# Overflow passes of the routed-expert layer: expert scheduling without lookahead and the matching weight-stream order

A Trainium2 kernel in Tile, reviewed for correctness before it was run.

## The reference

~~~python
import jax, jax.numpy as jnp
from jax import lax
import numpy as np
D_MODEL = 1024
BATCH = 1
SEQ = 256
DEPTH = 2
HEAD_DIM = 64
A_HEADS = D_MODEL // HEAD_DIM
A_CONFIGS = ((128, 1), (512, 4), (2048, 16))
N_A_GROUPS = len(A_CONFIGS)
B_Q_HEADS = D_MODEL // HEAD_DIM
B_KV_HEADS = 2
B_GROUP = B_Q_HEADS // B_KV_HEADS
B_WINDOW = 128
BLOCK = 128
D_FF = 2816
N_EXPERTS = 8
TOP_K = 2
D_EXPERT = 3584
PLE_DIM = 256
ROPE_THETA = 10000.0
EPS = 1e-6
NEG_INF = -1e30
N_A_LAYERS = (DEPTH + 1) // 2
N_B_LAYERS = DEPTH // 2
N_DENSE = (DEPTH + 1) // 2
N_MOE = DEPTH // 2
kernel_name = "yoco_dilated_swa_sink_moe_ple"
def _rmsnorm(x, g):
    xf = x.astype(jnp.float32)
    y = xf * lax.rsqrt(jnp.mean(xf * xf, axis=-1, keepdims=True) + EPS)
    return (y * g.astype(jnp.float32)).astype(x.dtype)
def _rope(t, pos):
    half = t.shape[-1] // 2
    inv = 1.0 / (ROPE_THETA ** (jnp.arange(half, dtype=jnp.float32) / half))
    ang = pos[:, None] * inv[None, :]
    cos = jnp.cos(ang)[:, None, :]
    sin = jnp.sin(ang)[:, None, :]
    tf = t.astype(jnp.float32)
    t1, t2 = tf[..., :half], tf[..., half:]
    return jnp.concatenate([t1 * cos - t2 * sin, t2 * cos + t1 * sin], axis=-1).astype(t.dtype)
def _band_keys(t, blk_axis):
    prev = lax.slice_in_dim(t, 0, t.shape[blk_axis] - 1, axis=blk_axis)
    pad = [(0, 0)] * t.ndim
    pad[blk_axis] = (1, 0)
    prev = jnp.pad(prev, pad)
    return jnp.concatenate([prev, t], axis=blk_axis + 1)
def _band_mask(nb, max_dist):
    qi = jnp.arange(BLOCK)[:, None] + BLOCK
    kj = jnp.arange(2 * BLOCK)[None, :]
    rel = qi - kj
    key_idx = jnp.arange(nb)[:, None, None] * BLOCK + kj[None] - BLOCK
    return (rel >= 0)[None] & (rel <= max_dist)[None] & (key_idx >= 0)
def _dilated_group(q, k, v, dil, steps):
    B, S, H, Dh = q.shape
    n = S // dil
    nb = -(-n // BLOCK)
    n_pad = nb * BLOCK
    def to_sub(t):
        t = jnp.moveaxis(t.reshape(B, n, dil, H, Dh), 2, 1)
        t = jnp.pad(t, ((0, 0), (0, 0), (0, n_pad - n), (0, 0), (0, 0)))
        return t.reshape(B, dil, nb, BLOCK, H, Dh)
    def from_sub(t):
        tail = t.shape[4:]
        t = t.reshape((B, dil, n_pad) + tail)[:, :, :n]
        return jnp.moveaxis(t, 1, 2).reshape((B, S) + tail)
    qs = to_sub(q)
    ks = _band_keys(to_sub(k), 2)
    vs = _band_keys(to_sub(v), 2)
    s = jnp.einsum('brnqhd,brnkhd->brnhqk', qs, ks,
                   preferred_element_type=jnp.float32) * (Dh ** -0.5)
    mask = _band_mask(nb, steps)[None, None, :, None]
    s = jnp.where(mask, s, NEG_INF)
    m = jnp.max(s, axis=-1, keepdims=True)
    pexp = jnp.exp(s - m)
    den = jnp.sum(pexp, axis=-1)
    o = jnp.einsum('brnhqk,brnkhd->brnqhd', pexp, vs.astype(jnp.float32))
    den_t = jnp.swapaxes(den, -1, -2)
    o = o / den_t[..., None]
    lse = jnp.swapaxes(m[..., 0] + jnp.log(den), -1, -2)
    return from_sub(o), from_sub(lse)
def _dilated_mixer(h, w_qkv, w_o, pos):
    B, S, _ = h.shape
    qkv = (h @ w_qkv).reshape(B, S, N_A_GROUPS, 3, A_HEADS, HEAD_DIM)
    outs, lses = [], []
    for g, (win, dil) in enumerate(A_CONFIGS):
        q = _rope(qkv[:, :, g, 0], pos)
        k = _rope(qkv[:, :, g, 1], pos)
        o, lse = _dilated_group(q, k, qkv[:, :, g, 2], dil, win // dil)
        outs.append(o)
        lses.append(lse)
    wts = jax.nn.softmax(jnp.stack(lses), axis=0)
    o = jnp.sum(wts[..., None] * jnp.stack(outs), axis=0)
    return o.reshape(B, S, A_HEADS * HEAD_DIM).astype(h.dtype) @ w_o
def _shared_kv(x, g, w_kv, pos):
    B, S, _ = x.shape
    kv = (_rmsnorm(x, g) @ w_kv).reshape(B, S, 2, B_KV_HEADS, HEAD_DIM)
    return _rope(kv[:, :, 0], pos), kv[:, :, 1]
def _swa_sink_mixer(h, k, v, w_q, sinks, w_o, pos):
    B, S, _ = h.shape
    nb = S // BLOCK
    q = _rope((h @ w_q).reshape(B, S, B_Q_HEADS, HEAD_DIM), pos)
    qb = q.reshape(B, nb, BLOCK, B_KV_HEADS, B_GROUP, HEAD_DIM)
    kb = _band_keys(k.reshape(B, nb, BLOCK, B_KV_HEADS, HEAD_DIM), 1)
    vb = _band_keys(v.reshape(B, nb, BLOCK, B_KV_HEADS, HEAD_DIM), 1)
    s = jnp.einsum('bnqhgd,bnkhd->bnhgqk', qb, kb,
                   preferred_element_type=jnp.float32) * (HEAD_DIM ** -0.5)
    mask = _band_mask(nb, B_WINDOW - 1)[None, :, None, None]
    s = jnp.where(mask, s, NEG_INF)
    sink = sinks.astype(jnp.float32).reshape(1, 1, B_KV_HEADS, B_GROUP, 1, 1)
    m = jnp.maximum(jnp.max(s, axis=-1, keepdims=True), sink)
    pexp = jnp.exp(s - m)
    den = jnp.sum(pexp, axis=-1, keepdims=True) + jnp.exp(sink - m)
    o = jnp.einsum('bnhgqk,bnkhd->bnqhgd', pexp / den, vb.astype(jnp.float32))
    return o.reshape(B, S, B_Q_HEADS * HEAD_DIM).astype(h.dtype) @ w_o
def _swiglu(h, w1, w3, w2):
    return (jax.nn.silu(h @ w1) * (h @ w3)) @ w2
def _moe(h, w_router, w1, w3, w2):
    logits = (h @ w_router).astype(jnp.float32)
    top_v, top_i = lax.top_k(logits, TOP_K)
    wts = jax.nn.softmax(top_v, axis=-1)
    gates = jnp.einsum('bske,bsk->bse',
                       jax.nn.one_hot(top_i, N_EXPERTS, dtype=jnp.float32), wts).astype(h.dtype)
    y = jnp.zeros_like(h)
    for e in range(N_EXPERTS):
        y = y + gates[..., e:e + 1] * _swiglu(h, w1[e], w3[e], w2[e])
    return y
def setup_inputs(seed: int = 0) -> dict:
    key = jax.random.key(seed)
    ks = iter(jax.random.split(key, 32))
    f32 = jnp.float32
    def w(shape, fan_in):
        return jax.random.normal(next(ks), shape, f32) * (fan_in ** -0.5)
    def gain(shape):
        return 1.0 + 0.05 * jax.random.normal(next(ks), shape, f32)
    qkv_cols = N_A_GROUPS * 3 * A_HEADS * HEAD_DIM
    return {
        "x": jax.random.normal(next(ks), (BATCH, SEQ, D_MODEL), f32),
        "p": jax.random.normal(next(ks), (DEPTH, BATCH, SEQ, PLE_DIM), f32),
        "attn_norm": gain((DEPTH, D_MODEL)),
        "ffn_norm": gain((DEPTH, D_MODEL)),
        "a_w_qkv": w((N_A_LAYERS, D_MODEL, qkv_cols), D_MODEL),
        "a_w_o": w((N_A_LAYERS, A_HEADS * HEAD_DIM, D_MODEL), A_HEADS * HEAD_DIM),
        "kv_norm": gain((D_MODEL,)),
        "kv_w": w((D_MODEL, 2 * B_KV_HEADS * HEAD_DIM), D_MODEL),
        "b_w_q": w((N_B_LAYERS, D_MODEL, B_Q_HEADS * HEAD_DIM), D_MODEL),
        "b_sinks": jax.random.normal(next(ks), (N_B_LAYERS, B_Q_HEADS), f32),
        "b_w_o": w((N_B_LAYERS, B_Q_HEADS * HEAD_DIM, D_MODEL), B_Q_HEADS * HEAD_DIM),
        "dense_w1": w((N_DENSE, D_MODEL, D_FF), D_MODEL),
        "dense_w3": w((N_DENSE, D_MODEL, D_FF), D_MODEL),
        "dense_w2": w((N_DENSE, D_FF, D_MODEL), D_FF),
        "moe_router": w((N_MOE, D_MODEL, N_EXPERTS), D_MODEL),
        "moe_w1": w((N_MOE, N_EXPERTS, D_MODEL, D_EXPERT), D_MODEL),
        "moe_w3": w((N_MOE, N_EXPERTS, D_MODEL, D_EXPERT), D_MODEL),
        "moe_w2": w((N_MOE, N_EXPERTS, D_EXPERT, D_MODEL), D_EXPERT),
        "ple_norm": gain((DEPTH, D_MODEL)),
        "ple_w_gate": w((DEPTH, D_MODEL, D_MODEL), D_MODEL),
        "ple_w_proj": w((DEPTH, PLE_DIM, D_MODEL), PLE_DIM),
        "final_norm": gain((D_MODEL,)),
    }
def reference(x, p, attn_norm, ffn_norm, a_w_qkv, a_w_o, kv_norm, kv_w, b_w_q, b_sinks,
              b_w_o, dense_w1, dense_w3, dense_w2, moe_router, moe_w1, moe_w3, moe_w2,
              ple_norm, ple_w_gate, ple_w_proj, final_norm):
    S = x.shape[1]
    pos = jnp.arange(S, dtype=jnp.float32)
    k_shared = v_shared = None
    for i in range(DEPTH):
        h = _rmsnorm(x, attn_norm[i])
        if i < N_A_LAYERS:
            x = x + _dilated_mixer(h, a_w_qkv[i], a_w_o[i], pos)
        else:
            j = i - N_A_LAYERS
            if j == 0:
                k_shared, v_shared = _shared_kv(x, kv_norm, kv_w, pos)
                h = _rmsnorm(x, attn_norm[i])
            x = x + _swa_sink_mixer(h, k_shared, v_shared, b_w_q[j], b_sinks[j], b_w_o[j], pos)
        h = _rmsnorm(x, ffn_norm[i])
        if i % 2 == 0:
            x = x + _swiglu(h, dense_w1[i // 2], dense_w3[i // 2], dense_w2[i // 2])
        else:
            x = x + _moe(h, moe_router[i // 2], moe_w1[i // 2], moe_w3[i // 2], moe_w2[i // 2])
        gate = jax.nn.sigmoid(_rmsnorm(x, ple_norm[i]) @ ple_w_gate[i])
        x = x + (p[i].astype(x.dtype) @ ple_w_proj[i]) * gate
    return _rmsnorm(x, final_norm)
_drawn_inputs = setup_inputs
def setup_inputs(seed=0):
    import zlib
    import numpy as np
    out = dict(_drawn_inputs(seed))
    spreads = {}
    factors = {'kv_norm': 2.892, 'b_sinks': 2.8, 'ple_norm': 2.959}
    for name, (base, spread) in spreads.items():
        noise = np.random.default_rng([zlib.crc32(name.encode()), seed]).standard_normal(out[name].shape)
        drawn = base * np.exp(spread * noise) if base else spread * noise
        out[name] = __import__('jax').numpy.asarray(drawn.astype(out[name].dtype))
    for name, factor in factors.items():
        out[name] = (out[name] * factor).astype(out[name].dtype)
    return out
~~~

## The kernel before

This version deadlocked:

~~~text
DeadlockException: Deadlock detected!
Tile xb_9916 (needed by I-9932, InstActivation from kernel.py::100) is waiting for a slot of tag 'xb' (without tag= or offset=, a tile's tag is its name) of pool 'sel_1' (bufs=1); all of that tag's slots are held by xb_9381.
Tile raw_9967 (needed by I-9968, InstDMACopy from kernel.py::168) is waiting for a slot of tag 'raw' (without tag= or offset=, a tile's tag is its name) of pool 'raw_1' (bufs=2); all of that tag's slots are held by raw_9919, raw_9921.
Tile scr_9940 (needed by I-9941, InstMatmult from kernel.py::264) is waiting for a slot of tag 'scr' (without tag= or offset=, a tile's tag is its name) of pool 'psS_1' (bufs=2); all of that tag's slots are held by scr_9923, scr_9933.
If the tiles on a line above must be live at the same time, raise bufs= for their tag or give some of them another tag.
  line 1246, in kernel: with tile.TileContext(nc) as tc:
~~~

Parts that the change does not touch are left out, as marked.

~~~python
from contextlib import ExitStack
from heapq import heappop, heappush
import numpy as np
import concourse.bass as bass
import concourse.tile as tile
from concourse import mybir
from concourse._compat import with_exitstack
F32 = mybir.dt.float32
F32R = mybir.dt.float32r
BF16 = mybir.dt.bfloat16
I32 = mybir.dt.int32
AF = mybir.ActivationFunctionType
OP = mybir.AluOpType
AX = mybir.AxisListType
PSUM = bass.MemoryType.PSUM
D = 1024
S = 256
NB = 2
DC = 8
HD = 64
EPS = 1e-6
NEG = -1e30
FD = 2816
FE = 3584
NE = 8
CAP = 96
NG = CAP // 32
BIG = 512.0
NRAW = 5
NMA = 2
NMB = 10
PLE_AT = 2
GY = 300.0
WARM = {(1, 1): 3}
WARM2 = 1
NHL = 3
AHEAD = ((1500, 2), (4000, 2), (4000, 2), (3000, 2), (2500, 2), (0, 4), (2500, 2), (3000, 4))
class Flow:
# ... lines 39 to 48 left out
    def due(self, *aps):
        t = 0.0
        for ap in aps:
            a, b = self.span(ap)
            for (lo, hi), v in self.ready.get(ap.tensor.name, {}).items():
                if lo < b and a < hi:
                    t = max(t, v)
        return t
    def put(self, ap, t):
        a, b = self.span(ap)
        old = self.ready.get(ap.tensor.name, {})
        self.ready[ap.tensor.name] = {k: v for k, v in old.items() if k[0] < a or b < k[1]}
        self.ready[ap.tensor.name][a, b] = t
    def run(self, engine, ns, aps):
# ... lines 63 to 66 left out
    def run_pe(self, ns, aps, due=None):
        self.now = max(self.now, self.due(*aps[1:]) if due is None else due) + ns
        self.put(aps[0], self.now + 190.0)
    def spawn(self, gen, t=0.0):
# ... lines 71 to 81 left out
    def upto(self, t):
        while self.heap and self.heap[0][0] <= max(self.now, t):
            self.step()
    def until(self, cond):
        while not cond():
            self.step()
    def drain(self):
        while self.heap:
            self.step()
# ... lines 91 to 110 left out
class Stream:
# ... lines 112 to 134 left out
    def due(self, lo, c):
        ts = self.times[lo.tensor.name]
        return ts[c * len(ts) // lo.shape[1]]
    def add(self, src, gain=None):
        self.specs.append((src, gain))
    def more(self, pool, n, tag, after, until=1 << 30):
        self.pools.append((pool, n, tag, until, [after] * n))
    def buffer(self, i):
        pool, n, tag, _, turns = min((p for p in self.pools if i < p[3]), key=lambda p: p[4][-p[1]])
        turns.append(i)
        return pool.tile([128, self.width], F32, name=tag, tag=tag), turns[-1 - n]
    def more_split(self, pool, n, until=1 << 30):
        self.hls.append((pool, n, until, [-1] * n))
    def skip_raw(self):
        while self.conv < len(self.specs) and isinstance(self.specs[self.conv][1], str):
            self.conv += 1
    def split_buffer(self, i):
        return min((p for p in self.hls if i < p[2]), key=lambda p: p[3][-p[1]])
    def room(self, low):
        if self.part is not None:
            return True
        self.skip_raw()
        if self.conv == len(self.specs):
            return False
        _, n, _, turns = self.split_buffer(self.conv)
        return turns[-n] < low
    def load(self, upto):
        dma = self.nc.sync.dma_start
        while self.loaded < min(upto, len(self.specs)):
            src, gain = self.specs[self.loaded]
            t, before = self.buffer(self.loaded)
            c, n = src.shape[1], int(np.prod(src.shape[2:]))
            if len(src.shape) == 3:
                dma(t[:, :c * n].rearrange("p (c n) -> p c n", c=c), src)
            else:
# ... lines 170 to 177 left out
    def ahead_raw(self, low):
        for i in range(low):
            self.done.setdefault(i, self.flow.now)
        while self.loaded < len(self.specs):
            _, n, _, _, turns = min((p for p in self.pools if self.loaded < p[3]), key=lambda p: p[4][-p[1]])
            if turns[-n] >= low:
                break
            self.load(self.loaded + 1)
    def next_raw(self, held=0):
# ... lines 187 to 193 left out
        if self.conv < self.loaded:
            self.flow.start(self.ahead(self.loaded, i - held))
        return t[:, :c * n].rearrange("p (c n) -> p c n", c=c)
    def piece(self):
        self.skip_raw()
        i = self.conv
        if self.part is None:
# ... lines 201 to 205 left out
            hi, lo = (pool.tile([128, self.width], F32R, name=k, tag=k) for k in ("whi", "wlo"))
            self.part = [t, hi, lo, c, n, 0, self.pieces if gain is None else c, gain]
        t, hi, lo, c, n, j, k, gain = self.part
        m = c * n
        q = slice(m * j // k, m * (j + 1) // k)
        if gain is None:
            self.act.activation(hi[:, q], t[:, q], AF.Copy)
            self.vec.tensor_tensor(lo[:, q], t[:, q], hi[:, q].bitcast(F32), op=OP.subtract)
# ... lines 214 to 219 left out
        if j + 1 == k:
# ... lines 221 to 225 left out
            self.done[i] = self.flow.due(lo)
    def ahead(self, upto, low):
        f = self.flow
        yield f.now + 1.0
        while self.conv < upto and self.room(low):
            t = max(f.queue.get("act", 0.0), f.queue.get("vec", 0.0))
            if t > f.now + self.slack:
# ... lines 233 to 240 left out
    def next(self, held=0):
# ... lines 242 to 245 left out
        if self.look:
            self.flow.start(self.ahead(i + 1 + self.look, i - held))
        return self.ready.pop(i)
class Parts:
    def __init__(self, tiles, need=None):
        self.h, self.l = tiles
        self.need = need or (lambda c: None)
@with_exitstack
def trunk(ctx, tc, x, p, attn_norm, ffn_norm, a_w_qkv, a_w_o, kv_norm, kv_w, b_w_q, b_sinks,
          b_w_o, dense_w1, dense_w3, dense_w2, moe_router, moe_w1, moe_w3, moe_w2,
          ple_norm, ple_w_gate, ple_w_proj, final_norm, masks, rope, mats, lessm, out):
    nc = tc.nc
    ctx.enter_context(tc.manual_schedule())
# ... lines 259 to 269 left out
    def pool(name, bufs, stack=ctx, **kw):
        return stack.enter_context(tc.tile_pool(name=name, bufs=bufs, reuse_waits="tile", **kw))
# ... lines 272 to 281 left out
    st = Stream(nc, scal, vec, flow, rawp, 3, 2048)
    gcol = consts.tile([128, 6, DC], F32, name="gcol")
    def rows(w, r0, nr, c0, ncol):
        return w[r0:r0 + nr, c0:c0 + ncol].rearrange("(c p) n -> p c n", p=128)
    def add_square(s, w, gain=None):
        for k in range(2):
            for n in range(2):
                s.add(rows(w, 512 * k, 512, 512 * n, 512), None if gain is None else gain[:, 4 * k:4 * k + 4])
    def add_ffn(s, seq):
        prev = None
        for item in list(seq) + [None]:
            if item is not None:
                w1, w3, w2, f0, fn = item
                nr = s.width * 128 // fn
                for w in (w1, w3):
                    for r in range(0, D, nr):
                        s.add(rows(w, r, nr, f0, fn))
            if prev is not None:
                pw, p0, pn = prev
                nr = s.width * 128 // D
                for r in range(0, pn, nr):
                    s.add(rows(pw, p0 + r, nr, 0, D))
            if item is not None:
                prev = (w2, f0, fn)
    def add_moe(s, es, at=None, extra=None):
        prev = None
        where = 0
        for j, item in enumerate([(e, f0, fn) for e in es for f0, fn in moe_chunks] + [None]):
            if item is not None:
                e, f0, fn = item
                nr = s.width * 128 // fn
                for r in range(0, D, nr):
                    for w in (moe_w1, moe_w3):
                        s.add(rows(w[0, e], r, nr, f0, fn), "raw")
            if j == at:
                s.add(extra, "raw")
                where = len(s.specs)
            if prev is not None:
                e, f0, fn = prev
                for r in range(0, fn, s.width * 128 // D):
                    s.add(rows(moe_w2[0, e], f0 + r, s.width * 128 // D, 0, D), "raw")
            prev = item
        return where
    dense_chunks = [(0, 256)] + [(256 + 512 * i, 512) for i in range(5)]
    moe_chunks = [(0, 1024), (1024, 1024), (2048, 1024), (3072, 512)]
    def dense_seq():
        return [(dense_w1[0], dense_w3[0], dense_w2[0], f0, fn) for f0, fn in dense_chunks]
    wq = a_w_qkv[0].rearrange("(c p) (g t h n) -> p c g t h n", p=128, g=3, t=3, h=8)
    for hp in range(8):
        for g in range(3):
            for h in range(2):
                st.add(wq[:, 4 * h:4 * h + 4, g, :, hp, :])
    add_square(st, a_w_o[0])
    add_ffn(st, dense_seq())
    st.add(rows(ple_w_proj[0], 0, 256, 0, D))
    add_square(st, ple_w_gate[0], gcol[:, 2, :])
    st.add(rows(kv_w, 0, 1024, 0, 256), gcol[:, 3, :])
    for j in range(4):
        st.add(rows(b_w_q[0], 0, 1024, 256 * j, 256), gcol[:, 4, :])
    add_square(st, b_w_o[0])
    moe0 = len(st.specs)
    moe_cut = add_moe(st, range(NE), (NE - 1) * len(moe_chunks) + PLE_AT, rows(ple_w_proj[1], 0, 256, 0, D))
    add_square(st, ple_w_gate[1], gcol[:, 5, :])
    xt = [consts.tile([128, D], F32, name=f"x{tb}") for tb in range(NB)]
    ident = consts.tile([128, 128], F32, name="ident")
    for tb in range(NB):
        nc.sync.dma_start(xt[tb], x[0, 128 * tb:128 * (tb + 1), :])
        flow.put(xt[tb], (4100.0, 7300.0)[tb])
        if tb == 0:
            nc.scalar.dma_start(ident, mats[0])
            st.load(1)
    junk = consts.tile([128, 512], BF16, name="junk")
    neghalf = consts.tile([128, 1], F32, name="neghalf")
    vec.memset(neghalf, -0.5)
    nc.scalar.activation(junk[:, 0:1], neghalf, AF.Copy)
    ropet = consts.tile([128, NB, 2, HD], F32, name="ropet")
    def acc():
        return psA.tile([128, 512], F32, name="acc", tag="acc")
    def scr():
        return psB.tile([128, 512], F32, name="scr", tag="scr")
    def bcast(v, n, pl, name, **kw):
        t = pl.tile([128, n], F32, name=name, **kw)
        nc.sync.dma_start(t, bass.AP(tensor=v.tensor, offset=v.offset, ap=[[0, 128], [1, n]]))
        return t
    def gain(i, v):
        (nc.sync if i else nc.gpsimd).dma_start(gcol[:, i, :], v.rearrange("(c p) -> p c", p=128))
# ... lines 368 to 377 left out
    def hl_tiles(pl, shape, name, **kw):
        return tuple(pl.tile(shape, F32R, name=name + s, tag=name + s, **kw) for s in "hl")
# ... lines 380 to 388 left out
    def prod(dst, xs, c0, w, n0, n, start, stop, a=0, b=None):
        wh, wl = w
        k = wh.shape[1]
        for c in range(a, b or k):
            xs.need(c0 + c)
            due = max(flow.due(xs.h[:, c0 + c, :], xs.l[:, c0 + c, :]), st.due(wl, c))
            flow.upto(due)
            mm(dst, xs.h[:, c0 + c, :], wh[:, c, n0:n0 + n], due, start=start and c == 0, stop=False)
            mm(dst, xs.h[:, c0 + c, :], wl[:, c, n0:n0 + n], due, start=False, stop=False)
            mm(dst, xs.l[:, c0 + c, :], wh[:, c, n0:n0 + n], due, start=False, stop=stop and c == k - 1)
    class Norm:
        def __init__(self, gain=None, div=1, after=None):
# ... lines 401 to 407 left out
        def half(self, tb, n):
            if n == 0:
                self.ss[tb] = small.tile([128, 8], F32, name="ss", tag="ss")
# ... lines 411 to 415 left out
        def factor(self, tb):
# ... lines 417 to 419 left out
            nc.gpsimd.tensor_tensor(r, ms, neghalf, op=OP.pow)
            if self.after is not None:
                self.after(tb, r)
        def run(self, tb, n):
            yield flow.due(xt[tb][:, half(n)])
            hi, lo = self.dst[tb]
            if self.gain is None:
                turn(xt[tb][:, half(n)], self.dst[tb], 4 * n, 4)
            else:
# ... lines 429 to 440 left out
        def get(self, tb):
# ... lines 442 to 444 left out
            return Parts(self.dst[tb], need)
    def square(get, done, late=False, fine=False):
        cuts = [[(0, 512), (512, 512)]] * NB
        if fine:
            cuts = [cuts[0], [(0, 512), (512, 256), (768, 256)]]
        accs = [[scr() if tb == 1 and (late and c0 or c0 > 512) else acc() for c0, _ in cuts[tb]] for tb in range(NB)]
        for k in range(2):
            w = []
            for tb in range(NB):
                for a, b in [(0, 3), (3, 4)] if late and (k, tb) == (1, 0) else [(0, 4)]:
                    for (c0, cn), ps in zip(cuts[tb], accs[tb]):
                        n = c0 // 512
                        if len(w) == n:
                            w.append(st.next(len(w)))
                        prod(ps[:, :cn], get(tb), 4 * k, w[n], c0 % 512, cn, k == 0, k == 1 and b == 4, a, b)
                        if k == 1 and b == 4:
                            done(tb, slice(c0, c0 + cn), ps[:, :cn])
    def adder(nxt):
        def done(tb, cols, ps):
            v = xt[tb][:, cols]
            vec.tensor_tensor(v, v, ps, op=OP.add)
            nxt.half(tb, cols.start // 512)
        return done
    gst = ExitStack()
# ... lines 469 to 475 left out
    rtab = [consts.tile([128, 2, HD], F32, name=f"rtab{tb}") for tb in range(NB)]
# ... lines 477 to 489 left out
    def scores(S_h, qT, kT):
        for q, k in ((slice(0, 128), slice(0, 128)), (slice(128, 256), slice(0, 256))):
            for i in range(2):
                r = slice(64 * i, 64 * (i + 1))
                mm(S_h[i][:, q.start:q.start + k.stop], qT[r, q], kT[r, k], start=True, stop=True)
    def masked(Sm, mx, S_ps, m):
        for tb, (a, b) in enumerate(((0, 128), (128, 384))):
            vec.tensor_tensor_reduce(Sm[tb], S_ps[:, a:b], m[:, a:b], 1.0, -3e38, OP.add, OP.max, mx[tb])
    def turn_p(blks):
        t = scr()
        for b, blk in enumerate(blks):
            tr(t[:, 128 * b:128 * (b + 1)], blk)
        s = aw.tile([128, 384], F32, name="PT", tag="PT", bufs=4)
        act(s, t[:, :384], AF.Copy)
        return s
    def pv(o_ps, pts, V, first, last):
        for i in range(2):
            mm(o_ps[64 * i:64 * (i + 1), 0:256], V(i, 0), pts[i][:, 0:256], start=first, stop=False,
               skip_group_check=True)
        for i in range(2):
            mm(o_ps[64 * i:64 * (i + 1), 128:256], V(i, 1), pts[i][:, 256:384], start=False, stop=last,
               skip_group_check=True)
    def store_oT(oT, o_ps, hp):
        split(*[(oT[tb].h[:, hp, :], oT[tb].l[:, hp, :], o_ps[:, 128 * tb:128 * (tb + 1)]) for tb in range(NB)])
# ... lines 514 to 517 left out
    mask = mk.tile([128, 3, 384], F32, name="mask")
# ... lines 519 to 552 left out
    def unit(hp, g, P, pj):
        flow.until(lambda: turned[0] == 3 * hp + g)
        v = aw.tile([128, 2, 128], F32, name="v", tag="v", bufs=6)
        P.V.append(v)
        qks = []
        for tb in range(NB):
            qk = aw.tile([128, 256], F32, name="qk", tag="qk")
            tmp = aw.tile([128, 256], F32, name="tmp", tag="tmp", bufs=1)
# ... lines 561 to 571 left out
        qkS = aw.tile([128, 512], F32, name="qkS", tag="qkS")
# ... lines 573 to 581 left out
    for hp in range(8):
        P = Pair()
        P.V = []
        P.Sm = [(aw.tile([128, 3, 128], F32, name="SmA", tag=f"SmA{i}"),
                 aw.tile([128, 3, 256], F32, name="SmB", tag=f"SmB{i}")) for i in range(2)]
        P.stat = small.tile([128, 32], F32, name="stat", tag="stat")
        P.mx = P.stat[:, 0:12].rearrange("p (i t g) -> p i t g", i=2, t=2)
        for g in range(3):
# ... lines 590 to 592 left out
            for h, tb in ((0, 0), (0, 1), (1, 0), (1, 1)):
                xs = n_a0.get(tb)
                if h not in w:
                    w[h] = st.next()
                prod(pj[tb][:, :384], xs, 4 * h, w[h], 0, 384, h == 0, h == 1)
                if h == 1:
                    d = next(u)
            flow.spawn(u, d)
            if hp == 0 and g == 0:
                nc.sync.dma_start(mask, masks[:, 0:3, :])
    n_f0 = Norm(gain(1, ffn_norm[0]))
    square(lambda tb: oT[tb], adder(n_f0), True)
    at0.close()
    st.phase(1)
    def ffn_tail(ps, fn, pl, r, res):
        ss = []
        for tb, (h1, h3) in enumerate(ps):
            s = pl.tile([128, 512], F32, name="sil", tag=f"sil{tb}")
            if r is None:
                act(s[:, :fn], h1[:, :fn], AF.Silu)
                vec.tensor_tensor(s[:, :fn], s[:, :fn], h3[:, :fn], op=OP.mult)
# ... lines 614 to 616 left out
            ss.append(s)
        for tb, s in enumerate(ss):
            yield flow.due(s)
            dst = hl_tiles(pl, [128, 4, 128], f"hT{tb}")
            turn(s, dst, 0, fn // 128)
            res.append(Parts(dst))
    def ffn_h(get, nt, fn, pl, r, res):
        h1 = [scr() for _ in range(nt)]
        h3 = [scr() for _ in range(nt)]
# ... lines 626 to 657 left out
    def ple_load(pl, i):
        pts = []
        for tb in range(NB):
            pt = pl.tile([128, 256], F32, name=f"pt{i}{tb}")
# ... lines 662 to 671 left out
    def ple_proj(ppp, pTs):
        pps = []
        w = st.next()
        for tb in range(NB):
            pp = ppp.tile([128, D], F32, name="pp", tag=f"pp{tb}", bufs=1)
# ... lines 677 to 682 left out
    def gated(pl, pps, nrm, nxt):
        def done(tb, cols, ps):
            g = pl.tile([128, 512], F32, name="gate", tag="gate", bufs=2)[:, :cols.stop - cols.start]
# ... lines 686 to 694 left out
    tri = rt.tile([128, 128], F32, name="tri")
    ones = rt.tile([128, 128], F32, name="ones")
    iota = rt.tile([128, 128], F32, name="iota")
    less = rt.tile([128, 64], F32, name="less")
    rw = rt.tile([128, DC, NE], F32, name="rw")
# ... lines 700 to 703 left out
    mask1 = mk1.tile([128, 384], F32, name="mask1")
# ... lines 705 to 709 left out
    kT1 = mk1.tile([128, 2, 256], F32, name="kT1")
# ... lines 711 to 730 left out
    if True:
        aw = pool("aw1", 2, l1s)
        V = mk1.tile([128, 2, 128], F32, name="V1")
        kv_ready = set()
        def kv_tail(ps):
            ts = []
            for tb in range(NB):
                kr = aw.tile([128, 128], F32, name="kr", tag=f"SmA{tb}", bufs=3)
                tmp = aw.tile([128, 256], F32, name="tmp", tag="tmp", bufs=1)
                do_rope(kr, ps[tb][:, 0:128], tb, 2, tmp[:, :128])
                act(V[:, tb, :], ps[tb][:, 128:256], AF.Copy, scale=n_l1.r[tb])
                kd = aw.tile([128, 256], F32, name="kd", tag=f"SmB{tb}", bufs=3).rearrange("p (h t d) -> p h t d", h=2, t=2)
# ... lines 743 to 756 left out
        def pair1(hp, qS):
            kvh = hp // 4
            while len(running) == 3:
                yield flow.now + 300.0
            running.add(hp)
            Sm = [(aw.tile([128, 128], F32, name="SmA", tag=f"SmA{i}", bufs=3),
                   aw.tile([128, 256], F32, name="SmB", tag=f"SmB{i}", bufs=3)) for i in range(2)]
            stat = small.tile([128, 32], F32, name="stat", tag="stat")
# ... lines 765 to 788 left out
            o_ps = acc()
            pv(o_ps, pts, lambda i, kb: V[:, kb, 64 * kvh:64 * (kvh + 1)], True, True)
            running.remove(hp)
            if not oT:
                oT.extend(Parts(hl_tiles(xtpool, [128, DC, 128], f"xT{tb}"), need_o) for tb in range(NB))
            store_oT(oT, o_ps, hp)
            o_ready.add(hp)
        def quad(j, ps):
            flow.until(lambda: turned[0] == 24 + j)
            qks = []
            for tb in range(NB):
                qk = aw.tile([128, 256], F32, name="qk", tag="qk")
                tmp = aw.tile([128, 256], F32, name="tmp", tag="tmp", bufs=1)
# ... lines 802 to 805 left out
            yield flow.due(*qks)
            while 0 not in kv_ready:
                yield flow.now + 500.0
            qT = scr()
# ... lines 810 to 813 left out
            qS = aw.tile([128, 512], F32, name="qS", tag="qS")
# ... lines 815 to 823 left out
        for j in range(4):
            pq = [acc() for tb in range(NB)]
            u = quad(j, pq)
            for tb in range(NB):
                if j == 0:
                    xs = n_l1.get(tb)
                    wkv = wkv or st.next()
                    prod(pkv[tb][:, :256], xs, 0, wkv, 0, 256, True, True)
                    d = next(kt)
                    if tb == 1:
                        flow.spawn(kt, d)
                xs = n_l1.get(tb)
                if tb == 0:
                    w = st.next(1 if j == 0 else 0)
                prod(pq[tb][:, :256], xs, 0, w, 0, 256, True, True)
                d = next(u)
            flow.spawn(u, d)
        lg = rt.tile([128, NB, NE], F32, name="lg")
        d4 = rt.tile([128, NB, NE, NE], F32, name="d4")
        a4 = rt.tile([128, NB, NE, NE], F32, name="a4")
        rank = rt.tile([128, NB, NE], F32, name="rank")
        sel = rt.tile([128, NB, NE], F32, name="sel")
        posm = rt.tile([128, NB, NE], F32, name="posm")
        gates = rt.tile([128, NB, NE], F32, name="gates")
        rstat = rt.tile([128, 8], F32, name="rstat")
        cnt = rt.tile([128, 8], I32, name="cnt")
        g16 = "p t e -> p (t e)"
        f64 = "p e j -> p (e j)"
        def warm(n):
            t = scr()
            v = n_f1.h0[0]
            for _ in range(n):
                mm(t, v[:, :128], v, start=True, stop=True)
        class TokenNorm(Norm):
            def __init__(self, g):
# ... lines 859 to 862 left out
                self.xn = [xnp.tile([128, D], F32, name=f"xn{tb}") for tb in range(NB)]
            def half(self, tb, n):
                if n == 0:
                    self.ss[tb] = small.tile([128, 8], F32, name="ss", tag="ss")
                    self.r[tb] = self.ss[tb][:, 3:4]
                flow.start(self.run(tb, n))
            def run(self, tb, n):
                h = htok.tile([128, 512], F32, name="h", tag="h")
                vec.tensor_tensor(h, xt[tb][:, half(n)], self.gain[:, half(n)], op=OP.mult)
                yield flow.due(h)
                if self.logits is None:
                    self.logits = acc()
                t = transposes(h, 4)
                hT = htpool.tile([128, 512], F32, name="hT", tag="hT")
# ... lines 877 to 881 left out
                for c in range(4):
                    mm(self.logits[:, NE * tb:NE * (tb + 1)], hT[:, 128 * c:128 * (c + 1)], rw[:, 4 * n + c, :],
                       start=n == 0 and c == 0, stop=n == 1 and c == 3, skip_group_check=True)
                if (tb, n) in WARM:
                    warm(WARM[tb, n])
                if n == 0:
                    self.h0[tb] = h
                else:
                    r = self.r[tb]
                    vec.tensor_copy(lg[:, tb], self.logits[:, NE * tb:NE * (tb + 1)])
                    vec.tensor_tensor(d4[:, tb], lg[:, tb, None, :].to_broadcast([128, NE, NE]),
                                      lg[:, tb, :, None].to_broadcast([128, NE, NE]), op=OP.subtract)
                    a = a4[:, tb].rearrange(f64)
                    d = d4[:, tb].rearrange(f64)
# ... lines 896 to 907 left out
        def last(tb, cols, ps):
            nonlocal htok
            if htok is None:
                l1s.close()
                htok = pool("htok", 4, gst, side="right")
            if (tb, cols.start) == (1, 512):
                st.phase(5)
            add1(tb, cols, ps)
        square(lambda tb: oT[tb], last, True)
    early.close()
    selp = pool("sel", 2)
    st.more(pool("mwa", NMA), NMA, "mwa", moe0 - 2)
    mws = ExitStack()
    st.more(pool("mwb", NMB, mws), NMB, "mwb", moe0 - 2, moe_cut)
    psH = psY = moep = None
    def mm32(bank, j, xs, w, start, stop):
# ... lines 924 to 926 left out
    class Expert:
        def __init__(self, e):
            self.e = e
            self.P = selp.tile([128, NB, CAP], F32, name="P", tag="P")
            self.PT = selp.tile([128, NB, 128], F32R, name="PT", tag="PT")
            self.x = selp.tile([128, DC, CAP], F32, name="xb", tag="xb")
# ... lines 933 to 951 left out
        def combine(self, Y, nxt):
            y = [moep.tile([128, 512], F32, name="ysum", tag=f"y{n}", bufs=1) for n in range(2)]
            hi, lo = (moep.tile([128, D], F32R, name=k, tag=k, bufs=1) for k in ("yh", "yl"))
            for n in range(2):
                act(y[n][:CAP], Y[n][:CAP], AF.Copy)
            for n in range(2):
                for g, (bank, j) in enumerate((((1, 3), (2, 2), (2, 3)), ((0, 3), (2, 0), (2, 1)))[n]):
                    v = y[n][32 * g:32 * (g + 1)]
                    vec.tensor_tensor(v, v, Y[bank][32 * j:32 * (j + 1)], op=OP.add)
# ... lines 961 to 963 left out
            for tb in range(NB):
                for n in range(2):
                    t = scr()
                    mm(t, self.PT[:CAP, tb, :], hi[:CAP, half(n)], start=True, stop=False)
                    mm(t, self.PT[:CAP, tb, :], lo[:CAP, half(n)], start=False, stop=True)
                    v = xt[tb][:, half(n)]
                    vec.scalar_tensor_tensor(v, t, gates[:, tb, self.e:self.e + 1], v, op0=OP.mult, op1=OP.add)
                    if nxt is not None:
                        nxt(tb, n)
                    else:
                        yield flow.now + 900.0
    def hidden(E, fn, res):
        H = [psH.tile([128, 512], F32, name=f"H{i}", tag=f"H{i}") for i in range(3)]
        n = fn // 2
        kc = st.width // fn
        for k0 in range(0, DC, kc):
            w = [st.next_raw(i) for i in range(2)]
            for c in range(kc):
# ... lines 982 to 991 left out
                for i in range(2):
                    for g in (1, 2):
                        mm32(H[2], 2 * i + g - 1, x[g], b[i], **go)
        flow.start(hidden_tail(H, n, res))
    def hidden_tail(H, n, res):
        sa = moep.tile([128, 512], F32, name="sa", tag="sa", bufs=1)
        sb = moep.tile([128, 512], F32, name="sb", tag="sb", bufs=1)
# ... lines 999 to 1003 left out
        for v, m in ((sa, 128), (sb, 64)):
# ... lines 1005 to 1009 left out
            hT = moep.tile([128, 512], F32, name="hT", tag=f"hT{m}")
            (act if m == 128 else vec.tensor_copy)(*[hT[:, :m * n // 128], t[:, :m * n // 128]] + [AF.Copy] * (m == 128))
            out.append(hT[:, :m * n // 128].rearrange("p (i m) -> p i m", m=m))
        res.append(out)
    def output(Y, res, fn, first, last):
        flow.until(lambda: res)
        ha, hb = res[0]
        m = fn // 256
        nb = st.width // D
        for i in range(2 * m):
            if i % nb == 0:
                w = st.next_raw()
            x = [ha[:, i, 32 * g:32 * (g + 1)] for g in range(NG)] if i < m else \
                [ha[:, i - m, 96:128]] + [hb[:, i - m, 32 * g:32 * (g + 1)] for g in range(2)]
            a, b = (w[:, i % nb, half(n)] for n in range(2))
            flow.upto(max(flow.due(x[0]), flow.due(x[2]), flow.due(a)))
            go = dict(start=first and i < 2, stop=last and i >= 2 * m - 2)
            if i % 2 == 0:
                for g in range(NG):
                    mm32(Y[0], g, x[g], a, **go)
                mm32(Y[0], 3, x[0], b, **go)
                for g in (1, 2):
                    mm32(Y[2], g - 1, x[g], b, **go)
            else:
                for g in (1, 2):
                    mm32(Y[2], g + 1, x[g], a, **go)
                for g in range(NG):
                    mm32(Y[1], g, x[g], b, **go)
                mm32(Y[1], 3, x[0], a, **go)
    def experts(which, first=None, nxt=None, then={}):
        E = {} if first is None else {first.e: first}
        nf = len(moe_chunks)
        def begin(e):
            if e not in E:
                E[e] = Expert(e)
            flow.spawn(E[e].gather())
        def products(e, res, f, Y):
            output(Y, res, moe_chunks[f][1], f == 0, f == nf - 1)
            if f == nf - 1:
                flow.start(E[e].combine(Y, nxt if e == which[-1] else None))
        prev = None
        for e in which:
            if e == which[0] and first is None:
                begin(e)
            Y = [psY.tile([128, 512], F32, name=f"Y{i}", tag=f"Y{i}") for i in range(3)]
            for f, (f0, fn) in enumerate(moe_chunks):
                res = []
                hidden(E[e], fn, res)
                if (e, f) in then:
                    then[e, f]()
                if f == nf - 2 and e != which[-1]:
                    begin(e + 1)
                if prev is not None:
                    products(*prev)
                prev = (e, res, f, Y)
        products(*prev)
        flow.drain()
    def route():
        while 0 not in n_f1.chosen:
            yield flow.now + 100.0
        yield flow.due(sel)
        ps = acc()
        mm(ps[:, 0:8], tri, sel[:, 0], start=True, stop=False, skip_group_check=True)
        mm(ps[:, 8:16], ones, sel[:, 0], start=False, stop=False, skip_group_check=True)
        mm(ps[:, 16:24], ones, sel[:, 0], start=False, stop=False, skip_group_check=True)
        while 1 not in n_f1.chosen:
            yield flow.now + 100.0
        yield flow.due(sel)
        mm(ps[:, 8:16], tri, sel[:, 1], start=False, stop=False, skip_group_check=True)
        mm(ps[:, 16:24], ones, sel[:, 1], start=False, stop=True, skip_group_check=True)
        vec.scalar_tensor_tensor(posm.rearrange(g16), sel.rearrange(g16), -BIG, ps[:, 0:16], op0=OP.mult, op1=OP.add)
        if WARM2:
            warm(WARM2)
        first.append(Expert(0))
        vec.tensor_reduce(rstat[:, 0:1], ps[:, 16:24], axis=AX.X, op=OP.max)
        yield from first[0].gather()
        vec.tensor_copy(cnt[:, 0:1], rstat[:, 0:1])
        for tb in range(NB):
            vec.tensor_scalar(lg[:, tb], lg[:, tb], n_f1.r[tb], None, op0=OP.mult)
        vec.tensor_reduce(rstat[:, 1:3], lg, axis=AX.X, op=OP.max)
        vec.tensor_tensor(gates, lg, rstat[:, 1:3][:, :, None].to_broadcast([128, NB, NE]), op=OP.subtract)
        act(gates, gates, AF.Exp)
        yield flow.due(gates)
        vec.tensor_tensor(gates, gates, sel, op=OP.mult)
        vec.tensor_reduce(rstat[:, 3:5], gates, axis=AX.X, op=OP.add)
        vec.reciprocal(rstat[:, 5:7], rstat[:, 3:5])
        vec.tensor_tensor(gates, gates, rstat[:, 5:7][:, :, None].to_broadcast([128, NB, NE]), op=OP.mult)
    def expert_pools(sb, ps, k):
        nonlocal moep, psH, psY, psB
        moep = pool(f"moe{k}", 2, sb, side="right")
        psH = pool(f"psH{k}", 1, ps, space=PSUM)
        psY = pool(f"psY{k}", 1, ps, space=PSUM)
        psB = pool(f"psS{k}", 2, ps, space=PSUM)
    first = []
    st.ahead_raw(st.used)
    moes = ExitStack()
    flow.start(route())
    flow.until(lambda: first and len(first[0].ready) == 2)
    gst.close()
    banks.close()
    expert_pools(moes, banks, 1)
    experts(range(0, 4), first=first[0])
    most = nc.values_load(cnt[0:1, 0:1], min_val=0, max_val=S,
                          skip_runtime_bounds_check_because="a count of at most 256 tokens")
    st.ahead_raw(st.used)
    main = st
    moes.close()
    banks.close()
    def beyond(i):
        nonlocal st, selp
        sel1 = selp
        with ExitStack() as es:
            selp = pool(f"sel_{i}", 1, es, side="right")
            expert_pools(es, es, f"_{i}")
            st = Stream(nc, scal, vec, flow, pool(f"raw_{i}", 2, es, side="right"), 0, 1024, 2)
            add_moe(st, range(NE))
            vec.tensor_scalar(posm.rearrange(g16), posm.rearrange(g16), -float(CAP * i), None, op0=OP.add)
            experts(range(NE))
            vec.tensor_scalar(posm.rearrange(g16), posm.rearrange(g16), float(CAP * i), None, op0=OP.add)
        st = main
        selp = sel1
    with tc.If(most > CAP):
        beyond(1)
        with tc.If(most > 2 * CAP):
            beyond(2)
    ppp = pool("ppp", 1, side="right")
    expert_pools(moes, banks, 3)
    n_p1 = Norm(div=2)
    pT1 = []
    pps1 = []
    def load_p1():
        t = ppp.tile([128, 512], F32, name="p1")
        for tb in range(NB):
            nc.gpsimd.dma_start(t[:, 256 * tb:256 * (tb + 1)], p[1, 0, 128 * tb:128 * (tb + 1), :])
        flow.put(t, flow.now + 4000.0)
        def run():
            yield flow.due(t)
            ps = transposes(t, 4)
            v = ppp.tile([128, 2 * NB, 128], F32, name="pT1")
            act(flat(v), ps, AF.Copy)
            pT1.append(v)
        flow.start(run())
    def proj_p1():
# ... lines 1153 to 1155 left out
        for tb in range(NB):
            pp = ppp.tile([128, D], F32, name="pp", tag=f"pp{tb}")
# ... lines 1158 to 1167 left out
        st.phase(6)
    experts(range(4, NE), nxt=n_p1.half, then={(NE - 1, PLE_AT - 1): load_p1, (NE - 1, PLE_AT): proj_p1})
    st.phase(7)
    moes.close()
# ... lines 1172 to 1178 left out
    def finish(tb, cols):
        if cols.start == 0:
            fin.append((small.tile([128, 8], F32, name="ss", tag="ss"), plw.tile([128, D], F32, name="h", tag=f"h{tb}")))
        flow.start(finish_run(tb, cols, *fin[tb]))
    def finish_run(tb, cols, ss, h):
# ... lines 1184 to 1201 left out
        for n in range(2):
            nc.sync.dma_start(out[0, 128 * tb:128 * (tb + 1), half(n)], h[:, half(n)])
    square(n_p1.get, gated(plw, pps1, n_p1, finish), fine=True)
    flow.drain()
    tl.close()
    banks.close()
def _constants():
# ... lines 1209 to 1225 left out
    mats = np.stack([np.eye(128), (i[:, None] < i[None, :]) * 1.0, np.ones((128, 128)),
                     np.tile(i[None, :] - BIG, (128, 1))]).astype(np.float32)
    e = np.arange(NE)
    lessm = np.tile((e[None, :] < e[:, None]).reshape(1, -1), (128, 1)).astype(np.float32)
    return dict(masks=masks, rope=rope, mats=mats, lessm=lessm)
_INS = ["x", "p", "attn_norm", "ffn_norm", "a_w_qkv", "a_w_o", "kv_norm", "kv_w", "b_w_q", "b_sinks",
        "b_w_o", "dense_w1", "dense_w3", "dense_w2", "moe_router", "moe_w1", "moe_w3", "moe_w2",
        "ple_norm", "ple_w_gate", "ple_w_proj", "final_norm"]
def kernel(**inputs):
    import concourse.bacc as bacc
    from concourse.bass_utils import run_bass_kernel_spmd
    nc = bacc.Bacc("TRN2", target_bir_lowering=False, num_devices=1)
    arrays = {}
    for name in _INS:
# ... lines 1240 to 1242 left out
    args = [nc.dram_tensor(n, a.shape, mybir.dt.from_np(a.dtype), kind="ExternalInput").ap()
            for n, a in arrays.items()]
    out = nc.dram_tensor("out", (1, S, D), F32, kind="ExternalOutput").ap()
# ... lines 1246 to 1249 left out
~~~

## The change

The overflow passes run the eight experts again for tokens beyond the first 96 slots, using small pools: one slot per selection tile and two weight buffers. The change adds an `ahead=False` mode to `experts`. In that mode each expert is gathered, computed chunk by chunk and combined before the next one begins. The weight stream for these passes is rebuilt one chunk at a time, so each chunk's `w2` blocks directly follow its `w1`/`w3` blocks. The main path keeps its software-pipelined order.

~~~diff
--- before.py
+++ after.py
@@ -302,12 +302,12 @@
                 for r in range(0, pn, nr):
                     s.add(rows(pw, p0 + r, nr, 0, D))
             if item is not None:
                 prev = (w2, f0, fn)
-    def add_moe(s, es, at=None, extra=None):
+    def add_moe(s, seq, at=None, extra=None):
         prev = None
         where = 0
-        for j, item in enumerate([(e, f0, fn) for e in es for f0, fn in moe_chunks] + [None]):
+        for j, item in enumerate(list(seq) + [None]):
             if item is not None:
                 e, f0, fn = item
                 nr = s.width * 128 // fn
                 for r in range(0, D, nr):
@@ -323,8 +323,10 @@
             prev = item
         return where
     dense_chunks = [(0, 256)] + [(256 + 512 * i, 512) for i in range(5)]
     moe_chunks = [(0, 1024), (1024, 1024), (2048, 1024), (3072, 512)]
+    def moe_seq(es):
+        return [(e, f0, fn) for e in es for f0, fn in moe_chunks]
     def dense_seq():
         return [(dense_w1[0], dense_w3[0], dense_w2[0], f0, fn) for f0, fn in dense_chunks]
     wq = a_w_qkv[0].rearrange("(c p) (g t h n) -> p c g t h n", p=128, g=3, t=3, h=8)
     for hp in range(8):
@@ -339,9 +341,9 @@
     for j in range(4):
         st.add(rows(b_w_q[0], 0, 1024, 256 * j, 256), gcol[:, 4, :])
     add_square(st, b_w_o[0])
     moe0 = len(st.specs)
-    moe_cut = add_moe(st, range(NE), (NE - 1) * len(moe_chunks) + PLE_AT, rows(ple_w_proj[1], 0, 256, 0, D))
+    moe_cut = add_moe(st, moe_seq(range(NE)), (NE - 1) * len(moe_chunks) + PLE_AT, rows(ple_w_proj[1], 0, 256, 0, D))
     add_square(st, ple_w_gate[1], gcol[:, 5, :])
     xt = [consts.tile([128, D], F32, name=f"x{tb}") for tb in range(NB)]
     ident = consts.tile([128, 128], F32, name="ident")
     for tb in range(NB):
@@ -1035,9 +1037,9 @@
                     mm32(Y[2], g + 1, x[g], a, **go)
                 for g in range(NG):
                     mm32(Y[1], g, x[g], b, **go)
                 mm32(Y[1], 3, x[0], a, **go)
-    def experts(which, first=None, nxt=None, then={}):
+    def experts(which, first=None, nxt=None, then={}, ahead=True):
         E = {} if first is None else {first.e: first}
         nf = len(moe_chunks)
         def begin(e):
             if e not in E:
@@ -1048,22 +1050,28 @@
             if f == nf - 1:
                 flow.start(E[e].combine(Y, nxt if e == which[-1] else None))
         prev = None
         for e in which:
-            if e == which[0] and first is None:
+            if e == which[0] and first is None or not ahead:
                 begin(e)
             Y = [psY.tile([128, 512], F32, name=f"Y{i}", tag=f"Y{i}") for i in range(3)]
             for f, (f0, fn) in enumerate(moe_chunks):
                 res = []
                 hidden(E[e], fn, res)
                 if (e, f) in then:
                     then[e, f]()
+                if not ahead:
+                    products(e, res, f, Y)
+                    continue
                 if f == nf - 2 and e != which[-1]:
                     begin(e + 1)
                 if prev is not None:
                     products(*prev)
                 prev = (e, res, f, Y)
-        products(*prev)
+            if not ahead:
+                flow.drain()
+        if ahead:
+            products(*prev)
         flow.drain()
     def route():
         while 0 not in n_f1.chosen:
             yield flow.now + 100.0
@@ -1121,11 +1129,12 @@
         with ExitStack() as es:
             selp = pool(f"sel_{i}", 1, es, side="right")
             expert_pools(es, es, f"_{i}")
             st = Stream(nc, scal, vec, flow, pool(f"raw_{i}", 2, es, side="right"), 0, 1024, 2)
-            add_moe(st, range(NE))
+            for item in moe_seq(range(NE)):
+                add_moe(st, [item])
             vec.tensor_scalar(posm.rearrange(g16), posm.rearrange(g16), -float(CAP * i), None, op0=OP.add)
-            experts(range(NE))
+            experts(range(NE), ahead=False)
             vec.tensor_scalar(posm.rearrange(g16), posm.rearrange(g16), float(CAP * i), None, op0=OP.add)
         st = main
         selp = sel1
     with tc.If(most > CAP):
~~~

## The check

The check is the build for the chip, then a run in the instruction-level simulator with its race detector on. The run must end, and the outputs must be finite and agree with the reference within bounds. The ways it can end:

A. it passes
B. a data race: two accesses to the same memory (SBUF, PSUM or DRAM) that nothing orders, a PSUM bank conflict among them
C. a semaphore race: a wait that different increments can meet, or an increment or clear that is not ordered with a wait and can change what the wait sees
D. deadlock or hang: instructions wait on each other for ever, whether the build finds the cycle, the simulator stops, or the run times out
E. NaN or inf turns up in an output or on the way
F. wrong values: finite, but they differ from the reference by more than the check allows
G. a read of memory that was never written or still holds another tile's data, or an access out of bounds
H. the build refuses the kernel: no space, an operand or instruction that the hardware rules do not allow, or a check of the builder such as low-precision accumulation
I. the chip stops the program with an error

## The review, before the run

**Old cycle.** `begin(e + 1)` ran at `f == nf - 2`, so ACT was asked to write the next `xb` while `hidden(E[e], ...)` of the last chunk still had to read the current one. `sel_1` has one slot. ACT stalled there, the `psS_1` slots were not drained, PE stalled, and the `raw_1` loads stalled behind PE. `PT` had the same weakness, because `combine` reads it last.

**Selection tiles now.** `begin(e)` is called once per trip through `or not ahead`, and for `which[0]` it still runs only once. The last readers of `xb` are the four `hidden` calls. The last reader of `PT` is `combine`, which the last `products` starts and `flow.drain()` finishes. All readers are therefore emitted before expert e+1 first writes `P`, `PT` or `xb`, so one slot suffices.

**Weight order.** `add_moe(st, [item])` emits the interleaved `w1`/`w3` blocks, then the `None` trip emits `w2`.
- For fn=1024 and width 1024, `nr` is 128, giving 8 pairs and then 8 `w2` blocks. `hidden` takes 8 pairs (`kc` = 1). `output` takes 2m = 8 blocks (`nb` = 1).
- For fn=512, `nr` is 256, giving 4 pairs and 4 `w2` blocks. `hidden` takes 4 pairs (`kc` = 2) and `output` takes 4 blocks.
- Consumption is `hidden(f)` then `products(f)`, so both order and counts match.

**Raw slots.** A pair needs two tiles at once and there are two buffers. `ahead_raw` stops at `turns[-n] >= low`, so a load only replaces a tile whose matmuls are already emitted. DMA order equals PE order, so no cycle forms.

**PSUM.** `psH` 3, `psY` 3 and `psS` 2 make exactly 8 banks.
- `output` begins with `flow.until(lambda: res)`, so `hidden_tail` has emitted its work and the H banks can be reused by the next chunk.
- Y is read by `combine` before the next expert's first write.
- Start flags depend on `f == 0` and `i < 2`, as before. Chunks of one expert still accumulate in order, and `hidden` writes other banks between them.
- `scr` has two slots. Less work is interleaved than in the main path, which already got past scheduling for experts 0 to 3 with the same count.

**SBUF working tiles.** `sa`, `sb`, `yh`, `yl` and `ysum` have one slot each. Only one `hidden_tail` and one `combine` are alive at a time, so each old reader precedes the new writer.

**Main path.** `moe_seq(range(NE))` yields the old list, so `at`, `where` and `moe_cut` keep their values. `ahead=True` preserves every old branch, including the final `products(*prev)`. `moe_seq` is defined before its first use, and `moe_chunks` exists by then.

**Numerics.** Selected tokens hold position − 512. Subtracting 96 or 192 shifts the next range onto the iota values, and earlier tokens fall below −512. Unselected tokens stay far above the range, which ends at −417 for 96 slots. The values are small integers, so adding the shift back is exact. No product or sum within an expert changes order.

**Conditional block.** `beyond(2)` is opened after the pools of `beyond(1)` close. `st` and `selp` are restored, and each `experts` call ends with a drain, so no generator carries a tile past its pool.

**Least trust.** The elided start of `hidden`'s inner loop must wait until `gather` has emitted `xb`, because in this mode `hidden` follows `begin` at once for every expert. The same immediate sequence already exists for the main path's `experts(range(4, NE), ...)`, and for the first expert of the old overflow pass, so that wait must be there. The second risk is code after the conditional blocks, which the earlier build never reached. It resembles the first half, with the `then` hooks and `n_p1.half` added. `proj_p1` still finds its block between chunk 2's `w1`/`w3` and chunk 1's `w2`.

Chances: A 76%, B 2%, C 1%, D 9%, E 1%, F 4%, G 3%, H 3%, I 1%.

Forecast: A

## The result

The version gave wrong values.

~~~text
output 0 (1, 256, 1024): relative error 8.891e-02 (under 2e-2 is asked for); farthest at (0, 45, 99): -0.43407392501831055 for -1.2552857398986816
~~~

## The repair

A later version passed the same check. Against the failing version:

~~~diff
--- before.py
+++ after.py
@@ -336,19 +336,20 @@
     add_square(st, a_w_o[0])
     add_ffn(st, dense_seq())
     st.add(rows(ple_w_proj[0], 0, 256, 0, D))
     add_square(st, ple_w_gate[0], gcol[:, 2, :])
     st.add(rows(kv_w, 0, 1024, 0, 256), gcol[:, 3, :])
     for j in range(4):
         st.add(rows(b_w_q[0], 0, 1024, 256 * j, 256), gcol[:, 4, :])
     add_square(st, b_w_o[0])
     moe0 = len(st.specs)
-    moe_cut = add_moe(st, moe_seq(range(NE)), (NE - 1) * len(moe_chunks) + PLE_AT, rows(ple_w_proj[1], 0, 256, 0, D))
+    add_moe(st, moe_seq(range(0, 4)))
+    moe_cut = add_moe(st, moe_seq(range(4, NE)), (NE - 5) * len(moe_chunks) + PLE_AT, rows(ple_w_proj[1], 0, 256, 0, D))
     add_square(st, ple_w_gate[1], gcol[:, 5, :])
     xt = [consts.tile([128, D], F32, name=f"x{tb}") for tb in range(NB)]
     ident = consts.tile([128, 128], F32, name="ident")
     for tb in range(NB):
         nc.sync.dma_start(xt[tb], x[0, 128 * tb:128 * (tb + 1), :])
         flow.put(xt[tb], (4100.0, 7300.0)[tb])
         if tb == 0:
             nc.scalar.dma_start(ident, mats[0])
             st.load(1)
~~~

## Why

**The fault.** The main weight stream and the main expert calls disagree at the join between experts 3 and 4. One call builds the stream over all eight experts:

`moe_cut = add_moe(st, moe_seq(range(NE)), (NE - 1) * len(moe_chunks) + PLE_AT, ...)`

`add_moe` emits a chunk's `w1`/`w3` blocks and then the previous chunk's `w2` blocks. Only the closing `None` trip emits a `w2` with no new `w1`/`w3` before it. Consumption, however, is cut in two: `experts(range(0, 4), first=first[0])`, then `experts(range(4, NE), ...)`. After its loop each call runs

`if ahead:` / `products(*prev)`

so the first call consumes the `w2` of (expert 3, chunk 3) before expert 4 starts.

**Counted out.** The main stream has width 2048, so `w2` blocks cover 256 rows. Around the join it holds:

1. (3,3) `w1`/`w3`: fn = 512, 512 rows per block, 4 blocks.
2. (3,2) `w2`: 4 blocks.
3. (4,0) `w1`/`w3`: fn = 1024, 256 rows per block, 8 blocks, alternating `w1` and `w3`.
4. (3,3) `w2`: 2 blocks.

The calls take:

1. `hidden` of (3,3): `kc` = 4, two trips of two, 4 blocks. Correct.
2. `output` of (3,2): 8 steps with `nb` = 2, 4 blocks. Correct.
3. `output` of (3,3): 4 steps, 2 blocks. It gets the first `w1` and `w3` blocks of expert 4 in place of `moe_w2` rows 3072 to 3583 of expert 3.
4. `hidden` of (4,0): 8 blocks. It gets the remaining six, shifted by one pair, and then the two `w2` blocks of (3,3) as its last `w1`/`w3` pair.

After these ten blocks the count agrees again, and everything later is aligned, `proj_p1` included. Every exchanged block has the same shape, `[128, 2, 1024]`, so no slice or rearrangement objects. The last chunk of expert 3 and the first chunk of expert 4 are finite but wrong, which gives the reported mismatch.

The same stream order and the same split stood in the version before, which the deadlock stopped. The change under review carried the disagreement over unaltered. Its own subject, the overflow pass, is not the cause.

**The repair.** `add_moe(st, moe_seq(range(0, 4)))` gives the first half its own `None` trip, so the `w2` of (3,3) follows that of (3,2) directly. The second call covers `moe_seq(range(4, NE))`. Its `at` becomes (8 − 5)·4 + 2 = 14, which is still expert 7, chunk 2, formerly index 30. `where` is an absolute length, and the same blocks precede it, so `moe_cut` keeps its value. All the changed lines belong to the cure, and it is a real one: stream order now equals consumption order.

**Not settled.** Part of `next_raw` is left out. That it hands out blocks strictly in list order is inferred, and the repair's success supports it. The size 8.891e-02 is not derived here. No run shows whether the overflow branch was executed, so nothing here tests its values.

## On a chip

Yes, a chip would also compute wrong values, because the DMAs fetch valid weights that the matmuls then use as other matrices. No ordering between engines and no timing is involved, and nothing in this exchange of blocks would raise an error. This rests on the code; no run on a chip is shown.

## The review in hindsight

The wrong step is the conclusion drawn from "**Main path.** `moe_seq(range(NE))` yields the old list, so `at`, `where` and `moe_cut` keep their values. `ahead=True` preserves every old branch, including the final `products(*prev)`." Both statements are true, but they prove only that the main path is unchanged. The forecast counted on it being right as well, although the old version had deadlocked and had never yielded a value.

The review matched stream order to consumption for the overflow pass, block by block, and did not do the same for the main stream. It even named the final `products(*prev)`. Setting that line beside the two calls `experts(range(0, 4), ...)` and `experts(range(4, NE), ...)`, against a single `add_moe`, shows one flush in the producer and two in the consumer.

The closing remark that the code after the conditional blocks "resembles the first half" passed over the join in the same way. The check that `proj_p1` finds its block was correct, but only because the stream realigns after ten blocks. The overflow analysis is not contradicted by any run.

## What to carry to other kernels

When a producer lists blocks in a software-pipelined order and a consumer takes them by position, compare the flush points: every place where the consumer empties its pipeline needs a matching one in the list. Equal block counts and equal shapes can hide a swap, so write out the order across each join. A path that a change leaves alone is not thereby correct when the previous version never ran to an output.
